# A change to a kernel

A Trainium2 kernel in raw Bass. Each change is traced through the code before it is run; then its result is given, and at the end why.

## The inputs

From the reference program:

~~~python
D_MODEL = 1024
BATCH = 1
SEQ = 128
DEPTH = 2
DEC_BATCH = 1
DEC_SEQ = 512
PAST_LEN = 128
GRID_W = 64
POOL_WINDOWS = (2, 4, 8, 16)
POOL_GROUPS = 4
POOL_GC = 128
POOL_WIDTH = POOL_GROUPS * POOL_GC
NA_HEADS = 8
NA_HEAD_DIM = 64
NA_WIDTH = NA_HEADS * NA_HEAD_DIM
NA_WIN_ROWS = 8
NA_WIN_COLS = 16
MLA_HEADS = 8
MLA_NOPE_DIM = 64
MLA_ROPE_DIM = 32
MLA_V_DIM = 64
MLA_QK_DIM = MLA_NOPE_DIM + MLA_ROPE_DIM
MLA_Q_LORA = 384
MLA_KV_LORA = 256
MLA_WIDTH = MLA_HEADS * MLA_V_DIM
N_BRANCHES = 3
BRANCH_WIDTH = 512
IN_SPLIT_SIZES = (POOL_WIDTH, NA_WIDTH, NA_WIDTH, NA_WIDTH, MLA_Q_LORA, MLA_KV_LORA, MLA_ROPE_DIM, N_BRANCHES * D_MODEL)
IN_COLS = POOL_WIDTH + 3 * NA_WIDTH + MLA_Q_LORA + MLA_KV_LORA + MLA_ROPE_DIM + N_BRANCHES * D_MODEL
N_GROUPS = 4
EXPERTS_PER_GROUP = 4
N_EXPERTS = N_GROUPS * EXPERTS_PER_GROUP
TOP_K = 2
EXPERT_FF = 256
ROPE_BASE = 10000.0
EPS = 1e-6
Q_BLOCK = 128
NEG_INF = -1e30
kernel_name = 'hybrid_diffusion_prefix_step'
~~~

The reference program's inputs, by name, type and shape:

~~~text
x_prompt: float32 [1, 128, 1024]
x_sample: float32 [1, 512, 1024]
cache_na_k: float32 [1, 2, 128, 8, 64]
cache_na_v: float32 [1, 2, 128, 8, 64]
cache_mla_ckv: float32 [1, 2, 128, 256]
cache_mla_kpe: float32 [1, 2, 128, 32]
c: float32 [1, 1024]
c_ctx: float32 [1024]
w_mod: float32 [2, 1024, 6144]
b_mod: float32 [2, 6144]
g_pre_mix: float32 [2, 1024]
g_post_mix: float32 [2, 1024]
g_pre_ffn: float32 [2, 1024]
g_post_ffn: float32 [2, 1024]
w_in: float32 [2, 1024, 5792]
w_pool: float32 [2, 4, 128, 128]
pool_scale: float32 [2, 512]
na_rpb: float32 [2, 8, 15, 31]
mla_q_norm: float32 [2, 384]
mla_w_uq: float32 [2, 384, 768]
mla_kv_norm: float32 [2, 256]
mla_w_ukv: float32 [2, 256, 1024]
w_branch: float32 [2, 3, 512, 1024]
w_out: float32 [2, 1024, 1024]
w_group_router: float32 [2, 1024, 4]
w_expert_router: float32 [2, 1024, 16]
w_exp_gate: float32 [2, 16, 1024, 256]
w_exp_up: float32 [2, 16, 1024, 256]
w_exp_down: float32 [2, 16, 256, 1024]
~~~

## The kernel

This version passes the check below. Parts that the changes do not touch are left out, as marked.

~~~python
import concourse.bass as bass
# ... lines 2 to 7 stand in the diff
AX_X = mybir.AxisListType.X
ds = bass.ds
P = 128
D = 1024
KD = D // P
N_CTX, N_LAT = 128, 512
T = N_CTX + N_LAT
TT = T // P
N_CACHE = 128
KEYS = T + N_CACHE
KT = KEYS // P
DEPTH = 2
GW = 64
ROWS = N_LAT // GW
WIN = 16
NH, HD = 8, 64
NM = NH * HD // P
RD = 32
QKD = HD + RD
QL, KVL = 384, 256
QT, KVT = QL // P, KVL // P
LOW = QL + KVL + RD
# ... lines 30 to 34 left out
FF = 256
# ... lines 36 to 39 left out
C_AT, L_AT = 8, 8 + N_CTX + 16
BLOCK = P
# ... lines 42 to 45 left out
U_AT, NQ_AT, NK_AT, NV_AT, LOW_AT, G_AT = 0, 512, 1024, 1536, 2048, 2048 + LOW
NPAIR = 3
NSLOT = 3
SLOT = 4096
LAG_PT, LAG_PV = 2, 3
def attention_steps():
    return [(h, t) for h in range(NH) for t in range(TT)]
# ... lines 53 to 56 left out
N_IN = 6
# ... lines 58 to 60 left out
        ("cnt", 0), ("mod", 10), ("mod", 11)]
def mod_before(n):
# ... lines 63 to 69 stand in the diff
        if t:
            jobs.append(("lowt", t - 1))
    jobs.append(("lowt", TT - 1))
    def attention(kind):
        units = attention_steps()
        for i in range(len(units) + LAG_PV):
# ... lines 76 to 79 left out
            if 0 <= i - LAG_PT < len(units):
                jobs.append((kind + "t", i - LAG_PT))
    attention("na")
    jobs += [("vm", t) for t in range(KT)] + [("kn", h) for h in range(NH)] + [("qm", h) for h in range(NH)]
    attention("ml")
    jobs += [("pool", g) for g in range(NM)]
# ... lines 86 to 100 stand in the diff
                     pool_scale, rpb_rows, q_norm, kv_norm, w_uq, w_ukv, w_branch, w_out, w_router,
                     w_gate, w_up, w_down, consts, zeros,
                     x_res, o_nk_t, o_nv, o_ckv_t, o_kpe):
    jobs, chunks = plan_jobs(), plan_chunks()
    PAIR_OF = {key: i % NPAIR for i, key in enumerate(jobs)}
    USE_OF = {key: i // NPAIR + 1 for i, key in enumerate(jobs)}
    SLOT_OF = {key: i % NSLOT for i, (key, _) in enumerate(chunks)}
    FILL_OF = {key: i // NSLOT + 1 for i, (key, _) in enumerate(chunks)}
    with ExitStack() as ctx:
        sems = []
        def sem(name):
            s = ctx.enter_context(nc.semaphore(name))
            sems.append(s)
# ... lines 114 to 130 stand in the diff
        router_sb = sb("router_sb", [P, KD * (NG + NE)])
        cols = sb("cols", [P, 2 * KD + NM + QT + KVT + 4])
        ids = sb("ids", [P, 64], U32)
        def view(buf, at, n, **kw):
            v = buf[:, at:at + n]
            if kw:
# ... lines 137 to 142 stand in the diff
        hb = view(pp, 0, 2 * D, a=2)
        h_t = view(hT, 0, KD * T, k=KD)
        nqT = view(r1, 0, NQ_W, m=NM)
        tb = view(r1, NQ_W, T_W, h=NH)
        nkT = view(r1, NQ_W + T_W, NK_W, m=NM)
        nv = view(r1, NQ_W + T_W + NK_W, NV_W, t=KT)
# ... lines 149 to 153 left out
        ckvT = view(low_t, QT * T, KVT * KEYS, k=KVT)
        ltm = view(low_tm, 0, 2 * LOW, a=2)
        probs = [view(pp, 0, T), view(pp, T, T), view(low_tm, 0, T)]
        probT = [view(pp, 2 * T, T), view(pp, 3 * T, T)]
        yT = [None, view(ysT, 0, NM * T, m=NM), view(ysT, NM * T, NM * T, m=NM)]
# ... lines 159 to 176 stand in the diff
        aux = [aux_na] * 4 + [aux_ml] * 2 + [view(low_tm, 0, 1024), view(low_t, 2 * D, 1024)] * 3
        modst = [st_in] * N_IN + [view(r1, tail, 512), view(pp, 2 * D, 512)] * 3
        w13 = [view(ring, (1 - s) * 6144, 4096) for s in range(2)]
        w2s = [view(ring, (1 - s) * 6144 + 4096, 2048) for s in range(2)]
        pro_w = [view(ring, i * SLOT, SLOT, k=KD) for i in range(3)] + [view(r1, 0, SLOT, k=KD)]
        pro_aux = view(r1, SLOT, 4 * 1024, a=4)
# ... lines 183 to 194 stand in the diff
            where[name] = (at, at + n)
            at += n
# ... lines 197 to 216 left out
        LG = NG + NE
# ... lines 218 to 235 left out
        src_id = [ids[:, 60:61], ids[:, 61:62]]
        src_ids = sb("src_ids", [P, NB], U32)[:, :]
# ... lines 238 to 243 stand in the diff
        h2_rows = nc.dram_tensor("h2_rows", [T, D], F32).ap()
        slot_token = nc.dram_tensor("slot_token", [NB * BLOCK, 1], U32).ap()
# ... lines 246 to 253 left out
        filled = [sem(f"filled{i}") for i in range(NPAIR)]
        freed = [sem(f"freed{i}") for i in range(NPAIR)]
        landed = [sem(f"landed{i}") for i in range(NSLOT)]
        aux_in = [sem(f"aux_in{i}") for i in range(2)]
        mod_row, bc_in, x_in = sem("mod_row"), sem("bc_in"), [sem(f"x_in{i}") for i in range(TT)]
        mod_stored = [sem(f"mod_stored{i}") for i in range(2)]
        bias_in, bias_masked, caches_in, small_in, kpe_in = (sem(n) for n in ("bias_in", "bias_masked", "caches_in", "small_in", "kpe_in"))
        pooled, pool_step, kpe_copied = (sem(n) for n in ("pooled", "pool_step", "kpe_copied"))
# ... lines 262 to 267 stand in the diff
        biased, exped, scaled, pv_done, o_freed = (sem(n) for n in ("biased", "exped", "scaled", "pv_done", "o_freed"))
        merged, x2_in, gb_in, bc2_in = sem("merged"), sem("x2_in"), sem("gb_in"), sem("bc2_in")
        x2_new, h2_ready, h2_stored = sem("x2_new"), sem("h2_ready"), sem("h2_stored")
        routed_a, routed_b, chosen, slots_ready, list_in, blocks_ready = (
            sem(n) for n in ("routed_a", "routed_b", "chosen", "slots_ready", "list_in", "blocks_ready"))
        scattered, id_ready, ran_on = sem("scattered"), sem("id_ready"), sem("ran_on")
        xg_in = [sem(f"xg_in{i}") for i in range(2)]
        picked = [sem(f"picked{i}") for i in range(TT)]
# ... lines 276 to 279 left out
        yo_stored = [sem(f"yo_stored{i}") for i in range(2)]
        mixed, x_stored, sq3, ms3, root3 = (sem(n) for n in ("mixed", "x_stored", "sq3", "ms3", "root3"))
        def pair_for(eng, key):
            if USE_OF[key] > 1:
                eng.wait_ge(freed[PAIR_OF[key]], USE_OF[key] - 1)
            return pair[PAIR_OF[key]]
        def await_job(eng, key):
            eng.wait_ge(filled[PAIR_OF[key]], USE_OF[key])
# ... lines 288 to 293 stand in the diff
        @block.sync
        def _(sp):
            sp.dma_start(cst[:, :], consts).then_inc(consts_in, 16)
            sp.dma_start(cvraw, c_t).then_inc(cv_in, 16)
            for i in range(4):
                sp.dma_start(pro_w[i], w_mod[0, :, i * 512:(i + 1) * 512].rearrange("(k p) n -> p k n", p=P)).then_inc(pro_in[i], 16)
            sp.dma_start(pro_aux[0:2], mod_aux[0, 0:4].rearrange("b r n -> r b n")).then_inc(pro_aux_in, 16)
            sp.dma_start(x_res, x0).then_inc(x_copied, 16)
            sp.wait_ge(pro_rows, 4)
            sp.dma_start(mod_rows[:, 0:4 * 512].rearrange("r (b n) -> r b n", b=4), pro_st[0:2]).then_inc(pro_stored, 16)
            with sp.Fori(0, DEPTH) as L:
                def src(key):
# ... lines 306 to 311 left out
                    if kind in ("u", "nq", "nk", "nv"):
                        c0 = {"u": U_AT, "nq": NQ_AT, "nk": NK_AT, "nv": NV_AT}[kind]
                        return wl[:, :, c0:c0 + 512]
                    if kind == "low":
                        c0 = LOW_AT + key[1] * (LOW // 2)
# ... lines 317 to 321 left out
                    if kind == "gate":
                        c0 = G_AT + key[2] * D + key[1] * 512
# ... lines 324 to 337 left out
                sp.wait_ge(pro_stored, 16)
                for g in range(2):
                    for i, c0 in enumerate((D, 0)):
                        sp.dma_start(bc1[g][:, i, :], mod_rows[g:g + 1, c0:c0 + D].partition_broadcast(P)).then_inc(bc_in, 16)
                sp.wait_ge(x_in[TT - 1], 16)
                h2_out = h2_rows.rearrange("(t p) d -> p t d", p=P)
# ... lines 344 to 350 stand in the diff
                        n = key[1]
# ... lines 352 to 363 stand in the diff
                    k, n = s.shape[1], s.shape[2]
                    dst = view(ring, SLOT_OF[key] * SLOT, k * n, k=k)
                    sp.dma_start(dst, s).then_inc(landed[SLOT_OF[key]], 16)
                for t in range(TT):
                    sp.wait_ge(h2_ready, t + 1)
                    sp.dma_start(h2_out[:, t, :], h2[:, t, :]).then_inc(h2_stored, 16)
                sp.wait_ge(scattered, 32 * TT)
# ... lines 371 to 397 left out
        def _(act):
# ... lines 399 to 401 left out
            with act.Fori(0, DEPTH) as L:
                def layer(t):
                    return t[ds(L, 1)]
                steps = [0]
                def chain(ins):
                    ins.then_inc(act_step, 1)
                    steps[0] += 1
                    act.wait_ge(act_step, steps[0])
                for t in range(TT):
                    act.dma_start(xt[:, t, :], x_res[t * P:(t + 1) * P, :]).then_inc(x_in[t], 16)
                act.dma_start(cols[:, 2 * KD:2 * KD + NM], layer(pool_scale).rearrange("a p n -> p (a n)")).then_inc(small_in, 16)
                act.dma_start(lown[:, 0:QT], layer(q_norm).rearrange("a p n -> p (a n)")).then_inc(small_in, 16)
# ... lines 414 to 419 stand in the diff
                                         ACT.Square, accum_out=ss[:, t:t + 1]).then_inc(sq_ready, 1)
                    act.wait_ge(ms_ready, t + 1)
                    nc.scalar.activation(rs[:, t:t + 1], rs[:, t:t + 1], ACT.Sqrt).then_inc(root_ready, 1)
# ... lines 423 to 448 stand in the diff
                                         accum_out=ss2[:, 2 * t:2 * t + 1])
                    nc.scalar.activation(pp[:, QL:QL + KVL], ps[:, LMID + QL:LMID + QL + KVL], ACT.Square,
                                         accum_out=ss2[:, 2 * t + 1:2 * t + 2]).then_inc(low_sq, 1)
                    if t >= 2:
                        await_job(act, ("lowt", t - 2))
# ... lines 454 to 463 left out
                units = attention_steps()
                def attention(kind, base):
                    for i in range(len(units) + LAG_PV):
# ... lines 467 to 473 left out
                        if i < len(units):
# ... lines 475 to 480 left out
                            else:
# ... lines 482 to 484 left out
                                nc.scalar.activation(probs[i % 3][:, 0:n], ps[:, MID:MID + n], ACT.Exp,
                                                     bias=negms[i % 3], scale=1.0 if kind == "na" else QKD ** -0.5,
                                                     accum_out=rsums[i % 3])\
                                    .then_inc(freed[PAIR_OF[(kind + "s", i)]], 1)
                attention("na", 0)
                act.wait_ge(caches_out, 48)
                for t in range(KT):
                    ps = await_job(act, ("vm", t))
                    nc.scalar.copy(vm[:, t, :], ps[:, 0:512]).then_inc(freed[PAIR_OF[("vm", t)]], 1)
                for h in range(NH):
# ... lines 495 to 506 stand in the diff
                    ps = await_job(act, ("gate", m, n))
                    if i >= 2:
# ... lines 509 to 515 stand in the diff
                def tail_transposed(t):
                    ps = await_job(act, ("ht", t))
                    if t >= 2:
                        await_job(act, ("lg", t - 2))
                    nc.scalar.copy(h2T[:, t % 2, :], ps[:, :]).then_inc(freed[PAIR_OF[("ht", t)]], 1)
# ... lines 521 to 523 left out
                for t in range(TT):
                    ps = await_job(act, ("y", t))
                    if t >= 2:
                        act.wait_ge(x2_new, t - 1)
                    nc.scalar.activation(yb[:, t % 2, :], ps[:, :], ACT.Square, accum_out=ss[:, t:t + 1]).then_inc(sq3, 1)
                    root(t, 2 * t + 1)
# ... lines 530 to 536 stand in the diff
                        tail_transposed(t - 1)
                tail_transposed(TT - 1)
# ... lines 539 to 542 left out
                await_mod_stored(act, N_IN)
# ... lines 544 to 576 left out
        def _(dve):
# ... lines 578 to 588 left out
            with dve.Fori(0, DEPTH) as L:
# ... lines 590 to 594 left out
                def mod_rows_of(n):
                    ps = await_job(dve, ("mod", n))
                    dve.wait_ge(aux_in[n % 2], 16 * (n // 2 + 1))
                    if mod_before(n) is not None:
                        await_mod_stored(dve, mod_before(n))
                    one = 1.0 if MODS[n][0] // 2 in (1, 4) else 0.0
                    V.scalar_tensor_tensor(out=modst[n][0:2], in0=ps[0:2, 0:512], scalar=one, in1=aux[n][0:2, 0:512],
# ... lines 602 to 607 stand in the diff
                    dve.wait_ge(root_ready, t + 1)
                    link(V.reciprocal(rstd[:, t:t + 1], rs[:, t:t + 1]))
# ... lines 610 to 613 left out
                    if t >= 2:
                        await_job(dve, ("xt", t - 2))
# ... lines 616 to 630 stand in the diff
                    tok = slice(t * P, (t + 1) * P)
                    V.tensor_tensor(cqT[:, :, tok], ps[:, 0:QL].rearrange("p (k c) -> p k c", k=QT),
                                    lown[:, 0:QT].unsqueeze(2).to_broadcast([P, QT, P]), ALU.mult)
                    V.tensor_tensor(ckvT[:, :, tok], ps[:, QL:QL + KVL].rearrange("p (k c) -> p k c", k=KVT),
                                    lown[:, QT:QT + KVT].unsqueeze(2).to_broadcast([P, KVT, P]), ALU.mult)
                    V.tensor_copy(kpeT[HD:QKD, tok], ps[HD:QKD, QL + KVL:QL + KVL + P])\
                        .then_inc(freed[PAIR_OF[("lowt", t)]], 1)
                dve.wait_ge(small_in, 80)
                for t in range(TT):
# ... lines 640 to 648 left out
                    last = V.tensor_scalar(tm[:, QL:QL + KVL], tm[:, QL:QL + KVL], rstd2[:, 2 * t + 1:2 * t + 2],
                                           None, ALU.mult)
                    if t:
# ... lines 652 to 658 left out
                        last = V.tensor_tensor(kp, kp, rot, ALU.add)
# ... lines 660 to 663 left out
                units = attention_steps()
# ... lines 665 to 714 left out
                for h in range(NH):
# ... lines 716 to 719 left out
                    V.tensor_tensor(qT[HD:QKD, h, N_CTX:T], ps[HD:QKD, lat], const("rope")[HD:QKD], ALU.mult)
                    V.tensor_tensor(swapped[HD:QKD], ps[QKD:P, lat], const("rope")[QKD:P], ALU.mult)\
                        .then_inc(freed[PAIR_OF[("qm", h)]], 1)
                    await_read(dve, ("qm", h))
                    V.tensor_tensor(qT[HD:QKD, h, N_CTX:T], qT[HD:QKD, h, N_CTX:T], swapped[HD:QKD], ALU.add)\
# ... lines 725 to 730 stand in the diff
                    out = mergedT[:, m, :] if n == 0 else prod[:, i % 2, :]
                    V.tensor_tensor(out, ps[:, MID:MID + T], sig[:, i % 2, :], ALU.mult)\
                        .then_inc(freed[PAIR_OF[("branch", m, n)]], 1)
                    if n:
                        await_read(dve, ("branch", m, n))
# ... lines 736 to 741 stand in the diff
                    dve.wait_ge(root3, count)
                    link(V.reciprocal(rstd[:, t:t + 1], rs[:, t:t + 1]))
                def logits(t):
                    ps = await_job(dve, ("lg", t))
                    V.tensor_copy(lg[:, t, :], ps[:, 0:LG]).then_inc(freed[PAIR_OF[("lg", t)]], 1)
                dve.wait_ge(gb_in, 32)
                dve.wait_ge(x2_in, 16)
# ... lines 749 to 819 left out
                for t in range(TT):
                    last = V.scalar_tensor_tensor(out=slots[:, t, :], in0=blk_start, scalar=float(BLOCK),
# ... lines 822 to 880 left out
        def _(pool):
            G = nc.gpsimd
            G.memset(src_ids, 0).then_inc(ids_zeroed, 1)
            pool.wait_ge(ids_zeroed, 1)
# ... lines 885 to 891 stand in the diff
                pool.dma_start(full[b], zeros).then_inc(rows_zeroed, 16)
            pool.wait_ge(consts_in, 16)
            with pool.Fori(0, DEPTH) as L:
                steps = [0]
                def link(ins):
# ... lines 897 to 908 stand in the diff
                    link(G.tensor_tensor(sum_a[:, 1:PADT], u[:, 0:PADT - 1], u[:, 1:PADT], ALU.add))
                    cur, nxt, lo, hi = sum_a, sum_b, 1, PADT
                    for d in (1, 2, 4)[:g]:
                        link(G.tensor_tensor(nxt[:, lo + d:hi - d], cur[:, lo:hi - 2 * d], cur[:, lo + 2 * d:hi], ALU.add))
                        cur, nxt, lo, hi = nxt, cur, lo + d, hi - d
                    link(G.tensor_scalar(nxt[:, C_AT:L_AT + N_LAT], cur[:, C_AT:L_AT + N_LAT], 1.0 / w, None, ALU.mult))
                    for i, (a, b) in enumerate(((C_AT, L_AT), (C_AT + N_CTX - 8, L_AT + N_LAT - 8))):
                        for c in (a, b):
                            ins = G.tensor_tensor(nxt[:, c:c + 8], nxt[:, c:c + 8], edge[:, g, i, :], ALU.mult)
                    link(ins)
                    G.tensor_tensor(u[:, C_AT:L_AT + N_LAT], nxt[:, C_AT:L_AT + N_LAT], u[:, C_AT:L_AT + N_LAT],
                                    ALU.subtract).then_inc(pooled, 1)
                    pool.wait_ge(pooled, g + 1)
                await_job(pool, ("vm", 0))
                await_read(pool, ("lowt", TT - 1))
# ... lines 924 to 929 stand in the diff
                                            tok_ids[:, i % TT:i % TT + 1], None).then_inc(scattered, 16)
                pool.wait_ge(list_in, 16)
# ... lines 932 to 959 left out
        def _(pe):
            pe.wait_ge(cv_ready, 1)
            pe.wait_ge(consts_in, 16)
            for i in range(4):
                pe.wait_ge(pro_in[i], 16)
                for k in range(KD):
                    last = nc.tensor.matmul(pair[i // 2][0:2, (i % 2) * 512:(i % 2 + 1) * 512], cvec[:, k, :],
# ... lines 967 to 969 left out
            with pe.Fori(0, DEPTH) as L:
                def chunk(key, k, n):
                    pe.wait_ge(landed[SLOT_OF[key]], 16 * FILL_OF[key])
                    return view(ring, SLOT_OF[key] * SLOT, k * n, k=k)
                def mm(out, lhsT, rhs, first, last):
                    return nc.tensor.matmul(out, lhsT, rhs, start=first, stop=last, skip_group_check=True)
                def channels(key, w, c0, kt, rhs, width, at_, rows=P):
                    ps = pair_for(pe, key)
                    half = width // 2
                    for j in range(2):
                        for k in range(kt):
# ... lines 981 to 986 stand in the diff
                        for k in range(kt):
                            last = mm(ps[:, a:a + n], lhs[:, k, t * P:(t + 1) * P], w[:, k, :], k == 0, k == kt - 1)
                    last.then_inc(filled[PAIR_OF[key]], 1)
                def turned(key, pieces):
                    ps = pair_for(pe, key)
                    for s, a in pieces:
                        last = nc.tensor.transpose(ps[0:s.shape[1], a:a + P], s, ident)
                    last.then_inc(filled[PAIR_OF[key]], 1)
                def modulate(n):
                    w = chunk(("mod", n), KD, 512)
                    ps = pair_for(pe, ("mod", n))
                    for k in range(KD):
                        last = mm(ps[0:2, 0:512], cvec[:, k, :], w[:, k, :], k == 0, k == KD - 1)
                    last.then_inc(filled[PAIR_OF[("mod", n)]], 1)
# ... lines 1001 to 1019 stand in the diff
                    tm = ltm[:, t % 2, :]
                    pieces = [(tm[:, k * P:(k + 1) * P], k * P) for k in range(QT + KVT)]
                    pieces.append((tm[:, QL + KVL - HD:LOW], QL + KVL))
                    turned(("lowt", t), pieces)
# ... lines 1024 to 1028 left out
                units = attention_steps()
                def attention(kind, base):
                    n_pairs = NM * (kind == "ml")
                    def scores(i):
# ... lines 1033 to 1039 left out
                        if t == 0:
                            last = mm(ps[:, MID:MID + P], q, k[:, 0:P], True, True)
                        else:
                            for j in range(2):
                                last = mm(ps[:, MID + j * (T // 2):MID + (j + 1) * (T // 2)], q,
                                          k[:, P + j * (T // 2):P + (j + 1) * (T // 2)], True, True)
                        last.then_inc(filled[PAIR_OF[(kind + "s", i)]], 1)
                    def transposes(i):
# ... lines 1048 to 1050 left out
                        for j in range(n):
                            last = nc.tensor.transpose(ps[:, j * P:(j + 1) * P], probs[i % 3][:, j * P:(j + 1) * P], ident)
                        last.then_inc(filled[PAIR_OF[(kind + "t", i)]], 1)
                    def values(i):
# ... lines 1055 to 1061 left out
                        for j, kt in enumerate(keys):
                            last = mm(opair[p0:p0 + HD, t * P:(t + 1) * P], v[:, kt, h * HD:(h + 1) * HD],
# ... lines 1064 to 1092 left out
                for g in range(NM):
                    ps = pair_for(pe, ("pool", g))
                    wg = wpool_sb[:, g * P:(g + 1) * P]
                    mm(ps[:, 1024 - T:512], wg, u_pad[:, g, C_AT:C_AT + N_CTX], True, True)
                    mm(ps[:, 512:1024], wg, u_pad[:, g, L_AT:L_AT + N_LAT], True, True)\
# ... lines 1098 to 1106 stand in the diff
                        pe.wait_ge(o_freed, 2 * NM)
                    channels(("branch", m, n), wb, (m % 4) * P, NM, yT[n], T, MID)
                pe.wait_ge(merged, KD)
                wa, wb = chunk(("out", 0), KD, 512), chunk(("out", 1), KD, 512)
# ... lines 1111 to 1115 left out
                def tail_logits(t):
                    await_read(pe, ("ht", t))
                    ps = pair_for(pe, ("lg", t))
                    for k in range(KD):
                        last = mm(ps[:, 0:LG], h2T[:, t % 2, k * P:(k + 1) * P], router_sb[:, k * LG:(k + 1) * LG],
# ... lines 1121 to 1140 left out
                def gathered(b, s, rnd):
                    pe.wait_ge(xg_in[s], rnd * 16 + 16)
                    pe.wait_ge(t_freed, b + 1)
                    for k in range(KD):
                        last = nc.tensor.transpose(pair[0][:, k * P:(k + 1) * P], xg[:, s, k * P:(k + 1) * P], ident)
                    last.then_inc(t_filled, 1)
                def up(b, s, rnd):
# ... lines 1148 to 1150 left out
                    for j in range(2 * FT):
                        w = w13[s][:, (j // FT) * 2048:(j // FT + 1) * 2048].rearrange("p (k f) -> p k f", k=KD)
                        for k in range(KD):
                            last = mm(pair[1][:, s * 512 + j * P:s * 512 + (j + 1) * P],
# ... lines 1155 to 1157 left out
                def down(b, s, rnd):
# ... lines 1159 to 1162 left out
                    for j in range(2):
                        for k in range(FT):
                            last = mm(out[:, j * 512:(j + 1) * 512], hid[:, s, k * P:(k + 1) * P],
# ... lines 1166 to 1222 left out
    c0 = np.clip(np.arange(GW) - WIN // 2, 0, GW - WIN)
# ... lines 1224 to 1263 left out
~~~

## The check

Each version is built for the chip and then run in the instruction-level simulator with its race detector on. The run must end, and the outputs must be finite and agree with the reference within bounds. A version can fail by a data race, a semaphore race, a deadlock, NaN or inf, wrong values, a read of memory that it has not written, or a refusal by the build. The simulator fills memory that was never written with NaN and refuses most reads of bytes that still belong to an earlier tile.

## Change 1, to the kernel above

~~~diff
--- before.py
+++ after.py
@@ -2,6 +2,7 @@
 from concourse import mybir
 from contextlib import ExitStack
 F32 = mybir.dt.float32
+F32R = mybir.dt.float32r
 U32 = mybir.dt.uint32
 ALU = mybir.AluOpType
 ACT = mybir.ActivationFunctionType
@@ -63,7 +64,7 @@
     return n - 1 if n < N_IN else n - 2 if n >= N_IN + 2 else None
 def plan_jobs():
     jobs = [("xt", t) for t in range(TT)]
-    jobs += [("nk", m) for m in range(NM)] + [("nv", t) for t in range(TT)]
+    jobs += [("nk", m) for m in range(NM)] + [("nv", a, t) for a in range(2) for t in range(TT)]
     jobs += [("nq", m) for m in range(NM)] + [("u", m) for m in range(NM)]
     for t in range(TT):
         jobs.append(("low", t))
@@ -86,15 +87,20 @@
     for m, n in MERGE:
         jobs += [("gate", m, n), ("branch", m, n)]
     return jobs + TAIL
+HALVES = [(("nk",), a, ("nk", 2 * a + 1)) for a in range(2)] + [(("nv",), a, ("nv", a, TT - 1)) for a in range(2)]
+HALVES += [((kind,), a, (kind, 2 * a + 1)) for kind in ("nq", "u") for a in range(2)]
+N_WIN = len(HALVES)
+HALVES += [(("gate", c, n), a, ("gate", 4 * c + 2 * a + 1, n)) for c in range(2) for n in range(3) for a in range(2)]
+HALF_OF = {(key, a): i for i, (key, a, _) in enumerate(HALVES)}
 def plan_chunks():
     def mods(a, b):
         return [(("mod", n), ("mod", n)) for n in range(a, b)]
-    chunks = [(("nk",), ("nk", NM - 1)), (("nv",), ("nv", TT - 1)), (("nq",), ("nq", NM - 1)), (("u",), ("u", NM - 1))]
+    chunks = [((kind,), None) for kind in ("nk", "nv", "nq", "u")]
     chunks += [(("low", 0), ("low", TT - 1)), (("low", 1), ("low", TT - 1))]
     chunks += mods(0, 4) + [(("ukv",), ("kn", NH - 1)), (("uq",), ("qm", NH - 1))] + mods(4, N_IN)
     for c in range(2):
         for n in range(3):
-            chunks += [(("gate", c, n), ("gate", 4 * c + 3, n)), (("branch", c, n), ("branch", 4 * c + 3, n))]
+            chunks += [(("gate", c, n), None), (("branch", c, n), ("branch", 4 * c + 3, n))]
     chunks += [(("out", 0), ("y", TT - 1)), (("out", 1), ("y", TT - 1))] + mods(N_IN, NMOD)
     return chunks
 def bass_hybrid_step(nc, x0, k_cache_t, v_cache, ckv_cache_t, kpe_cache_t, c_t, mod_aux, w_mod, w_in, w_pool,
@@ -114,17 +120,21 @@
             return s
         def sb(name, shape, dt=F32):
             return ctx.enter_context(nc.sbuf_tensor(name, shape, dt))
+        def twins(name, n):
+            with nc.sbuf_tensor(name + "_r", [P, n], F32R) as as_r:
+                pass
+            return sb(name, [P, n]), as_r
         ring = sb("ring", [P, NSLOT * SLOT])
         hT = sb("hT", [P, KD * T])
-        ysT = sb("ysT", [P, 2 * NM * T])
+        ysT, ysT_r = twins("ysT", 2 * NM * T)
         NQ_W, T_W, NK_W, NV_W = NM * T, NH * DR * GW, NM * KEYS, KT * 512
         R1_W = NQ_W + T_W + NK_W + NV_W
-        r1 = sb("r1", [P, R1_W])
-        pp = sb("pp", [P, 4 * T])
-        low_t = sb("low_t", [P, QT * T + KVT * KEYS])
-        low_tm = sb("low_tm", [P, 2 * LOW])
+        r1, r1_r = twins("r1", R1_W)
+        PART = KD * 256
+        mid, mid_r = twins("mid", 4 * PART)
+        LOW_W = QT * T + KVT * KEYS
+        assert LOW_W + KEYS + 2 * LOW + 4 * T <= 4 * PART
         u_sb = sb("u_sb", [P, NM * PADT])
-        kpeT = sb("kpeT", [P, KEYS])
         cst = sb("cst", [P, consts.shape[1]])
         small = sb("small", [P, 1000])
         wpool_sb = sb("wpool_sb", [P, NM * P])
@@ -137,6 +147,14 @@
                 (name, size), = kw.items()
                 v = v.rearrange(f"p ({name} z) -> p {name} z", **{name: size})
             return v
+        low_t = view(mid, 0, LOW_W)
+        kpeT = view(mid, LOW_W, KEYS)
+        low_tm = view(mid, LOW_W + KEYS, 2 * LOW)
+        pp = view(mid, LOW_W + KEYS + 2 * LOW, 4 * T)
+        w_high = [view(mid_r, 2 * i * PART, PART, k=KD) for i in range(2)]
+        w_low = [view(mid_r, (2 * i + 1) * PART, PART, k=KD) for i in range(2)]
+        h_high, h_low = view(ysT_r, 0, TT * D, t=TT), view(r1_r, NQ_W, TT * D, t=TT)
+        g_high, g_low = view(r1_r, 0, KD * T, k=KD), view(r1_r, KD * T, KD * T, k=KD)
         xt = view(ysT, 0, TT * D, t=TT)
         bc1 = [view(u_sb, 0, 2 * D, a=2),
                view(r1, NQ_W + T_W + NK_W, 2 * D, a=2)]
@@ -159,18 +177,18 @@
         u_pad = view(u_sb, 0, NM * PADT, m=NM)
         sum_a = view(ysT, NM * T, PADT)
         sum_b = view(ysT, NM * T + PADT, PADT)
-        mergedT = view(r1, 0, KD * T, k=KD)
-        yT[0] = view(r1, KD * T, NM * T, m=NM)
-        sig = view(r1, (KD + NM) * T, 2 * T, a=2)
-        prod = view(r1, (KD + NM + 2) * T, 2 * T, a=2)
-        x2 = view(r1, (KD + NM + 4) * T, TT * D, t=TT)
-        assert (KD + NM + 4) * T + TT * D <= R1_W
+        mergedT = view(hT, 0, KD * T, k=KD)
+        yT[0] = view(r1, 2 * KD * T, NM * T, m=NM)
+        sig = view(r1, (2 * KD + NM) * T, 2 * T, a=2)
+        prod = view(r1, (2 * KD + NM + 2) * T, 2 * T, a=2)
+        x2 = view(r1, KD * T, TT * D, t=TT)
         gb1 = view(u_sb, 0, 2 * D, a=2)
-        bc2 = view(hT, 0, 4 * D, a=4)
+        bc2 = view(r1, 0, 4 * D, a=4)
         yb = view(pp, 0, 2 * D, a=2)
         h2 = view(ysT, 0, TT * D, t=TT)
         h2T = view(low_t, 0, 2 * D, a=2)
-        tail = (KD + NM + 4) * T + TT * D
+        squares = view(r1, 4 * D, D)
+        tail = (2 * KD + NM + 4) * T
         assert NH * T + NH * KEYS + KT * 512 + 1024 <= R1_W and tail + 512 <= R1_W
         aux_na, aux_ml = view(ysT, NM * T + 2 * PADT, 1024), view(r1, R1_W - 1024, 1024)
         st_in = view(low_tm, T, 512)
@@ -183,12 +201,12 @@
         pro_st = view(r1, 2 * SLOT, 4 * 512, a=4)
         xg = view(r1, 0, 2 * D, a=2)
         xgT = view(r1, 2 * D, 2 * D, a=2)
-        yo = view(r1, 4 * D, 2 * D, a=2)
-        sil = view(r1, 6 * D, 2 * FF, a=2)
-        hid = view(r1, 6 * D + 2 * FF, 2 * FF, a=2)
+        yo = view(r1, 10 * D, 2 * D, a=2)
+        sil = view(r1, 12 * D, 2 * FF, a=2)
+        hid = view(r1, 12 * D + 2 * FF, 2 * FF, a=2)
         gb2 = view(u_sb, 0, 2 * D, a=2)
-        picks = [view(ysT, 2 * t * D, 2 * D, a=2) if t < 2 else view(r1, 2 * (t - 2) * D, 2 * D, a=2) for t in range(TT)]
-        assert 6 * D + 4 * FF <= (KD + NM + 4) * T
+        picks = [view(ysT, 2 * t * D, 2 * D, a=2) if t < 2 else view(r1, (0, 2, 10)[t - 2] * D, 2 * D, a=2) for t in range(TT)]
+        assert 10 * D >= 2 * KD * T and 12 * D + 4 * FF <= R1_W
         at = 0
         where = {}
         for name, n in CONST_COLS:
@@ -238,6 +256,7 @@
         pair = [ctx.enter_context(nc.psum_tensor(f"pair{i}", [P, 1024], F32)) for i in range(NPAIR)]
         opair = ctx.enter_context(nc.psum_tensor("opair", [P, 1024], F32))
         MID = 512 - T // 2
+        TMID = 512 - 2 * P
         KMID = 512 - KEYS // 2
         LMID = 512 - LOW // 2
         mod_rows = nc.dram_tensor("mod_rows", [2, MOD], F32).ap()
@@ -262,6 +281,8 @@
         dve_step, act_step = sem("dve_step"), sem("act_step")
         ms_ready, root_ready = sem("ms_ready"), sem("root_ready")
         sq_ready, h_ready = sem("sq_ready"), sem("h_ready")
+        high_ready, parts_ready, h_high_ready, h_parts_ready, g_high_ready, g_parts_ready = (
+            sem(n) for n in ("high_ready", "parts_ready", "h_high_ready", "h_parts_ready", "g_high_ready", "g_parts_ready"))
         low_sq, low_ms, low_root, low_scaled = sem("low_sq"), sem("low_ms"), sem("low_root"), sem("low_scaled")
         caches_out, kpe_out = sem("caches_out"), sem("kpe_out")
         q_ready = sem("q_ready")
@@ -288,6 +309,10 @@
             return pair[PAIR_OF[key]]
         def await_read(eng, key):
             eng.wait_ge(freed[PAIR_OF[key]], USE_OF[key])
+        def half_source(eng, i):
+            key, a, _ = HALVES[i]
+            eng.wait_ge(landed[SLOT_OF[key]], 16 * FILL_OF[key])
+            return view(ring, SLOT_OF[key] * SLOT, SLOT, k=KD)[:, :, a * 256:(a + 1) * 256]
         def await_mod_stored(eng, n):
             eng.wait_ge(mod_stored[n % 2], 16 * (n // 2 + 1))
         block = ctx.enter_context(nc.Block())
@@ -344,7 +369,10 @@
                 for i, (key, _) in enumerate(chunks):
                     if i >= NSLOT:
                         before, last_reader = chunks[i - NSLOT]
-                        await_job(sp, last_reader)
+                        if last_reader is None:
+                            sp.wait_ge(parts_ready, HALF_OF[(before, 1)] + 1)
+                        else:
+                            await_job(sp, last_reader)
                         if before[0] == "mod":
                             store_mods(before[1])
                     if key[0] == "mod":
@@ -352,12 +380,14 @@
                         j, ahead = MODS[n]
                         if mod_before(n) is not None:
                             store_mods(mod_before(n))
+                        if n == 0:
+                            await_job(sp, ("u", NM - 1))
                         if n == 4:
                             sp.wait_ge(o_freed, NM)
                         if n == N_IN:
                             store_mods(n - 1)
                             await_mod_stored(sp, n - 1)
-                            await_job(sp, ("pool", NM - 1))
+                            await_job(sp, ("gate", KD - 1, 2))
                         sp.dma_start(aux[n][0:2], mod_aux[ds((L + ahead) % DEPTH, 1)][:, j:j + 1].rearrange("a b r n -> (a b r) n"))\
                             .then_inc(aux_in[n % 2], 16)
                     s = src(key)
@@ -414,6 +444,11 @@
                 act.dma_start(lown[:, QT:QT + KVT], layer(kv_norm).rearrange("a p n -> p (a n)")).then_inc(small_in, 16)
                 act.dma_start(view(wpool_sb, 0, NM * P, g=NM), layer(w_pool).rearrange("a g c d -> c (a g) d")).then_inc(small_in, 16)
                 act.dma_start(view(router_sb, 0, KD * LG, k=KD), layer(w_router).rearrange("a (k p) n -> p (a k) n", p=P)).then_inc(small_in, 16)
+                def split_high(i):
+                    if i >= 2:
+                        await_job(act, HALVES[i - 2][2])
+                    w = half_source(act, i)
+                    nc.scalar.copy(w_high[i % 2], w).then_inc(high_ready, 1)
                 for t in range(TT):
                     act.wait_ge(x_in[t], 16)
                     nc.scalar.activation(hT[:, t * D:(t + 1) * D], xt[:, t, :],
@@ -423,26 +458,37 @@
                 act.wait_ge(pro_stored, 16)
                 act.dma_start(nkT[:, :, T:KEYS], layer(k_cache_t).rearrange("a (m p) t -> p (a m) t", p=P)).then_inc(caches_in, 16)
                 act.dma_start(nv[:, KT - 1, :], layer(v_cache).rearrange("a p n -> p (a n)")).then_inc(caches_in, 16)
+                for t in range(TT):
+                    ps = await_job(act, ("xt", t))
+                    nc.scalar.copy(h_high[:, t, :], ps[:, :]).then_inc(h_high_ready, 1)
+                    nc.scalar.copy(h_t[:, :, t * P:(t + 1) * P], ps[:, :].rearrange("p (k c) -> p k c", k=KD))\
+                        .then_inc(freed[PAIR_OF[("xt", t)]], 1)
+                    if t == 2:
+                        split_high(0)
+                split_high(1)
+                for m in range(NM):
+                    ps = await_job(act, ("nk", m))
+                    nc.scalar.copy(nkT[:, m, 0:T], ps[:, TMID:TMID + T]).then_inc(freed[PAIR_OF[("nk", m)]], 1)
+                    if m % 2:
+                        split_high(2 + m // 2)
+                await_read(act, ("nk", NM - 1))
+                act.dma_start(layer(o_nk_t).rearrange("a (m p) t -> p (a m) t", p=P), nkT[:, :, 0:N_CTX]).then_inc(caches_out, 16)
+                split_high(4)
+                split_high(5)
+                await_read(act, ("nv", 1, 0))
+                act.dma_start(layer(o_nv).rearrange("a p n -> p (a n)"), nv[:, 0, :]).then_inc(caches_out, 16)
+                for m in range(NM):
+                    ps = await_job(act, ("nq", m))
+                    nc.scalar.mul(nqT[:, m, :], ps[:, TMID:TMID + T], HD ** -0.5).then_inc(freed[PAIR_OF[("nq", m)]], 1)
+                    if m % 2:
+                        split_high(6 + m // 2)
+                await_job(act, ("u", NM - 1))
                 act.dma_start(ckvT[:, :, T:KEYS], layer(ckv_cache_t).rearrange("a (k p) t -> p (a k) t", p=P)).then_inc(caches_in, 16)
                 act.dma_start(kpeT[HD:QKD, T:KEYS], layer(kpe_cache_t).rearrange("a p t -> p (a t)")).then_inc(caches_in, 16)
                 tr = layer(rpb_rows).rearrange("a q h r c -> q (a h) r c")
                 tb4 = tb.rearrange("p h (r c) -> p h r c", c=GW)
                 act.dma_start(tb4[0:GW], tr[:, :, 1:1 + DR, :]).then_inc(bias_in, 16)
                 act.dma_start(tb4[GW:P], tr[:, :, 0:DR, :]).then_inc(bias_in, 16)
-                for t in range(TT):
-                    ps = await_job(act, ("xt", t))
-                    nc.scalar.copy(h_t[:, :, t * P:(t + 1) * P], ps[:, :].rearrange("p (k c) -> p k c", k=KD))\
-                        .then_inc(freed[PAIR_OF[("xt", t)]], 1)
-                for m in range(NM):
-                    ps = await_job(act, ("nk", m))
-                    nc.scalar.copy(nkT[:, m, 0:T], ps[:, MID:MID + T]).then_inc(freed[PAIR_OF[("nk", m)]], 1)
-                await_read(act, ("nk", NM - 1))
-                act.dma_start(layer(o_nk_t).rearrange("a (m p) t -> p (a m) t", p=P), nkT[:, :, 0:N_CTX]).then_inc(caches_out, 16)
-                await_read(act, ("nv", 0))
-                act.dma_start(layer(o_nv).rearrange("a p n -> p (a n)"), nv[:, 0, :]).then_inc(caches_out, 16)
-                for m in range(NM):
-                    ps = await_job(act, ("nq", m))
-                    nc.scalar.mul(nqT[:, m, :], ps[:, MID:MID + T], HD ** -0.5).then_inc(freed[PAIR_OF[("nq", m)]], 1)
                 for t in range(TT):
                     ps = await_job(act, ("low", t))
                     nc.scalar.activation(pp[:, 0:QL], ps[:, LMID:LMID + QL], ACT.Square,
@@ -495,12 +541,14 @@
                     ps = await_job(act, ("kn", h))
                     nc.scalar.copy(kT[0:HD, h, :], ps[0:HD, KMID:KMID + KEYS]).then_inc(freed[PAIR_OF[("kn", h)]], 1)
                 attention("ml", len(units))
+                split_high(N_WIN)
+                act.wait_ge(pv_done, 2 * len(units))
+                for n in (N_IN - 2, N_IN - 1):
+                    await_mod_stored(act, n)
+                split_high(N_WIN + 1)
                 for g in range(NM):
                     ps = await_job(act, ("pool", g))
                     nc.scalar.mul(yT[0][:, g, :], ps[:, 1024 - T:1024], psc[:, g:g + 1]).then_inc(freed[PAIR_OF[("pool", g)]], 1)
-                for n in (N_IN - 2, N_IN - 1):
-                    await_mod_stored(act, n)
-                act.dma_start(x2, x_res.rearrange("(t p) d -> p t d", p=P)).then_inc(x2_in, 16)
                 for g in range(2):
                     act.dma_start(gb1[:, g, :], mod_rows[g:g + 1, 2 * D:3 * D].partition_broadcast(P)).then_inc(gb_in, 16)
                 for i, (m, n) in enumerate(MERGE):
@@ -509,7 +557,10 @@
                         await_read(act, ("branch", *MERGE[i - 2]))
                     nc.scalar.activation(sig[:, i % 2, :], ps[:, MID:MID + T], ACT.Sigmoid)\
                         .then_inc(freed[PAIR_OF[("gate", m, n)]], 1)
+                    if i % 2 and N_WIN + 2 + i // 2 < len(HALVES):
+                        split_high(N_WIN + 2 + i // 2)
                 await_job(act, ("gate", KD - 1, 2))
+                act.dma_start(x2, x_res.rearrange("(t p) d -> p t d", p=P)).then_inc(x2_in, 16)
                 for g in range(2):
                     act.dma_start(bc2[:, 2 * g, :], mod_rows[g:g + 1, 4 * D:5 * D].partition_broadcast(P)).then_inc(bc2_in, 16)
                     act.dma_start(bc2[:, 2 * g + 1, :], mod_rows[g:g + 1, 3 * D:4 * D].partition_broadcast(P)).then_inc(bc2_in, 16)
@@ -530,7 +581,7 @@
                     act.wait_ge(x2_new, t + 1)
                     if t >= 1:
                         act.wait_ge(sq3, 2 * t)
-                    nc.scalar.activation(hT[:, 4 * D:5 * D], x2[:, t, :], ACT.Square,
+                    nc.scalar.activation(squares, x2[:, t, :], ACT.Square,
                                          accum_out=ss[:, t:t + 1]).then_inc(sq3, 1)
                     root(t, 2 * t + 2)
                     if t:
@@ -602,6 +653,10 @@
                                            op0=ALU.add, op1=ALU.add).then_inc(freed[PAIR_OF[("mod", n)]], 1)
                     await_read(dve, ("mod", n))
                     V.tensor_tensor(modst[n][0:2], modst[n][0:2], aux[n][0:2, 512:1024], ALU.mult).then_inc(mod_row, 1)
+                def split_low(i):
+                    dve.wait_ge(high_ready, i + 1)
+                    w = half_source(dve, i)
+                    V.tensor_tensor(w_low[i % 2], w, w_high[i % 2], ALU.subtract).then_inc(parts_ready, 1)
                 for t in range(TT):
                     dve.wait_ge(sq_ready, t + 1)
                     V.tensor_scalar(rs[:, t:t + 1], ss[:, t:t + 1], 1.0 / D, EPS, ALU.mult, ALU.add).then_inc(ms_ready, 1)
@@ -616,15 +671,21 @@
                     link(V.scalar_tensor_tensor(out=hb[:, t % 2, :], in0=xt[:, t, :], scalar=rstd[:, t:t + 1],
                                                 in1=rows[:, 0, :], op0=ALU.mult, op1=ALU.mult))
                     V.tensor_tensor(hb[:, t % 2, :], hb[:, t % 2, :], rows[:, 1, :], ALU.add).then_inc(h_ready, 1)
-                for t in range(TT):
-                    ps = await_job(dve, ("nv", t))
-                    V.tensor_copy(nv[:, t, :], ps[:, 0:512]).then_inc(freed[PAIR_OF[("nv", t)]], 1)
+                for i in range(4):
+                    split_low(i)
+                for a in range(2):
+                    for t in range(TT):
+                        ps = await_job(dve, ("nv", a, t))
+                        V.tensor_copy(nv[:, t, a * 256:(a + 1) * 256], ps[:, 0:256]).then_inc(freed[PAIR_OF[("nv", a, t)]], 1)
+                    split_low(4 + a)
+                for i in range(6, N_WIN):
+                    split_low(i)
                 for a, b in ((0, C_AT), (C_AT + N_CTX, L_AT), (L_AT + N_LAT, PADT)):
                     V.memset(u_pad[:, :, a:b], 0.0)
                 for m in range(NM):
                     ps = await_job(dve, ("u", m))
-                    V.tensor_copy(u_pad[:, m, C_AT:C_AT + N_CTX], ps[:, MID:MID + N_CTX])
-                    V.tensor_copy(u_pad[:, m, L_AT:L_AT + N_LAT], ps[:, MID + N_CTX:MID + T])\
+                    V.tensor_copy(u_pad[:, m, C_AT:C_AT + N_CTX], ps[:, TMID:TMID + N_CTX])
+                    V.tensor_copy(u_pad[:, m, L_AT:L_AT + N_LAT], ps[:, TMID + N_CTX:TMID + T])\
                         .then_inc(freed[PAIR_OF[("u", m)]], 1)
                 def low_transposed(t):
                     ps = await_job(dve, ("lowt", t))
@@ -725,6 +786,9 @@
                         .then_inc(q_ready, 1)
                     dve.wait_ge(q_ready, h + 1)
                 attention("ml", len(units))
+                for i in range(N_WIN, N_WIN + 2):
+                    split_low(i)
+                dve.wait_ge(g_parts_ready, KD)
                 for i, (m, n) in enumerate(MERGE):
                     ps = await_job(dve, ("branch", m, n))
                     await_read(dve, ("gate", m, n))
@@ -736,6 +800,8 @@
                         ins = V.tensor_tensor(mergedT[:, m, :], mergedT[:, m, :], prod[:, i % 2, :], ALU.add)
                         if n == 2:
                             ins.then_inc(merged, 1)
+                    if i % 2 and N_WIN + 2 + i // 2 < len(HALVES):
+                        split_low(N_WIN + 2 + i // 2)
                 def inverse_root(t, count):
                     dve.wait_ge(sq3, count)
                     V.tensor_scalar(rs[:, t:t + 1], ss[:, t:t + 1], 1.0 / D, EPS, ALU.mult, ALU.add).then_inc(ms3, 1)
@@ -885,7 +951,7 @@
             with nc.allow_non_contiguous_dma(reason="four-byte rows"):
                 pool.dma_start(slot_token.rearrange("(b p) o -> p (b o)", p=P), src_ids).then_inc(list_zeroed, 16)
             pool.wait_ge(list_zeroed, 16)
-            await_job(pool, ("nk", 0))
+            await_job(pool, ("xt", 0))
             full = expert_out.rearrange("(b p) d -> b p d", p=P)
             least = 2 * T // BLOCK
             for b in range(least, NB):
@@ -897,12 +963,17 @@
                     ins.then_inc(pool_step, 1)
                     steps[0] += 1
                     pool.wait_ge(pool_step, steps[0])
+                for t in range(TT):
+                    pool.wait_ge(h_high_ready, t + 1)
+                    await_read(pool, ("xt", t))
+                    G.tensor_tensor(h_low[:, t, :].rearrange("p (k c) -> p k c", k=KD), h_t[:, :, t * P:(t + 1) * P],
+                                    h_high[:, t, :].rearrange("p (k c) -> p k c", k=KD), ALU.subtract)\
+                        .then_inc(h_parts_ready, 1)
                 pool.wait_ge(bias_in, 32)
                 tbr = r1[:, NQ_W:NQ_W + T_W].rearrange("p (r c) -> p r c", c=GW)
                 G.tensor_tensor(tbr, tbr, const("mask").unsqueeze(1).to_broadcast([P, NH * DR, GW]), ALU.add)\
                     .then_inc(bias_masked, 1)
                 await_read(pool, ("u", NM - 1))
-                await_job(pool, ("xt", TT - 1))
                 edge = const("edge").rearrange("p (g a b) -> p g a b", g=NM, a=2)
                 for g, w in enumerate(POOL_W):
                     u = u_pad[:, g, :]
@@ -924,6 +995,12 @@
                 pool.wait_ge(caches_in, 64)
                 for h in range(NH):
                     G.tensor_copy(kT[HD:QKD, h, :], kpeT[HD:QKD, :]).then_inc(kpe_copied, 1)
+                await_job(pool, ("mls", len(attention_steps()) - 1))
+                for k in range(KD):
+                    G.tensor_copy(g_high[:, k, :], h_t[:, k, :]).then_inc(g_high_ready, 1)
+                for k in range(KD):
+                    pool.wait_ge(g_high_ready, k + 1)
+                    G.tensor_tensor(g_low[:, k, :], h_t[:, k, :], g_high[:, k, :], ALU.subtract).then_inc(g_parts_ready, 1)
                 pool.wait_ge(slots_ready, 1)
                 for i in range(2 * TT):
                     pool.indirect_dma_start(slot_token, bass.IndirectOffsetOnAxis(ap=slot_ids[:, i:i + 1], axis=0),
@@ -981,6 +1058,22 @@
                             last = mm(ps[0:rows, at_ + j * half:at_ + (j + 1) * half], w[:, k, c0:c0 + rows],
                                       rhs[:, k, j * half:(j + 1) * half], k == 0, k == kt - 1)
                     last.then_inc(filled[PAIR_OF[key]], 1)
+                def three_products(out, w_parts, x_parts, first, last):
+                    for j, (a, b) in enumerate(((0, 0), (0, 1), (1, 0))):
+                        ins = mm(out, w_parts[a], x_parts[b], first and j == 0, last and j == 2)
+                    return ins
+                by_tile = [(TMID + 128 * a, 128 * (b - a), lambda k, a=a, b=b: [x[:, a:b, k * P:(k + 1) * P] for x in (h_high, h_low)])
+                           for a, b in ((0, 2), (2, TT))]
+                by_channel = [(MID + a, T // 2, lambda k, a=a: [x[:, k, a:a + T // 2] for x in (g_high, g_low)])
+                              for a in (0, T // 2)]
+                def channels_split(key, i, c0, pieces):
+                    pe.wait_ge(parts_ready, i + 1)
+                    ps = pair_for(pe, key)
+                    for a, n, parts_at in pieces:
+                        for k in range(KD):
+                            w = [x[i % 2][:, k, c0:c0 + P] for x in (w_high, w_low)]
+                            last = three_products(ps[:, a:a + n], w, parts_at(k), k == 0, k == KD - 1)
+                    last.then_inc(filled[PAIR_OF[key]], 1)
                 def tokens(key, parts, kt, lhs, t):
                     ps = pair_for(pe, key)
                     for w, a, n in parts:
@@ -1001,19 +1094,22 @@
                 for t in range(TT):
                     pe.wait_ge(h_ready, t + 1)
                     turned(("xt", t), [(hb[:, t % 2, k * P:(k + 1) * P], k * P) for k in range(KD)])
+                pe.wait_ge(h_parts_ready, TT)
+                for m in range(NM):
+                    channels_split(("nk", m), m // 2, m % 2 * P, by_tile)
+                for a in range(2):
+                    pe.wait_ge(parts_ready, 3 + a)
+                    for t in range(TT):
+                        ps = pair_for(pe, ("nv", a, t))
+                        for k in range(KD):
+                            last = three_products(ps[:, 0:256], [x[:, t, k * P:(k + 1) * P] for x in (h_high, h_low)],
+                                                  [x[a][:, k, :] for x in (w_high, w_low)], k == 0, k == KD - 1)
+                        last.then_inc(filled[PAIR_OF[("nv", a, t)]], 1)
+                for m in range(NM):
+                    channels_split(("nq", m), 4 + m // 2, m % 2 * P, by_tile)
+                for m in range(NM):
+                    channels_split(("u", m), 6 + m // 2, m % 2 * P, by_tile)
                 await_read(pe, ("xt", TT - 1))
-                w = chunk(("nk",), KD, 512)
-                for m in range(NM):
-                    channels(("nk", m), w, m * P, KD, h_t, T, MID)
-                w = chunk(("nv",), KD, 512)
-                for t in range(TT):
-                    tokens(("nv", t), [(w, 0, 512)], KD, h_t, t)
-                w = chunk(("nq",), KD, 512)
-                for m in range(NM):
-                    channels(("nq", m), w, m * P, KD, h_t, T, MID)
-                w = chunk(("u",), KD, 512)
-                for m in range(NM):
-                    channels(("u", m), w, m * P, KD, h_t, T, MID)
                 wa, wb = chunk(("low", 0), KD, LOW // 2), chunk(("low", 1), KD, LOW // 2)
                 def low_transposes(t):
                     pe.wait_ge(low_scaled, t + 1)
@@ -1098,9 +1194,10 @@
                         .then_inc(filled[PAIR_OF[("pool", g)]], 1)
                 for m, n in MERGE:
                     if m % 4 == 0:
-                        wg = chunk(("gate", m // 4, n), KD, 512)
                         wb = chunk(("branch", m // 4, n), NM, 512)
-                    channels(("gate", m, n), wg, (m % 4) * P, KD, h_t, T, MID)
+                    if n == 0 and m == 0:
+                        pe.wait_ge(g_parts_ready, KD)
+                    channels_split(("gate", m, n), HALF_OF[(("gate", m // 4, n), m % 4 // 2)], m % 2 * P, by_channel)
                     if n == 0 and m == 0:
                         await_read(pe, ("pool", NM - 1))
                     if n == 2 and m == 0:
~~~

### Trace

1. The diff in order.
- Names: `F32R`; jobs `("nv", a, t)`; `HALVES`, `N_WIN` = 8, `HALF_OF`; chunks with reader `None`.
- Memory: `twins` gives float32 and float32r handles for `ysT`, `r1` and `mid`. `mid` holds `low_t`, `kpeT`, `low_tm`, `pp` and four weight parts. `mergedT` moves to `hT`; `yT[0]`, `sig`, `prod`, `x2`, `bc2`, `squares`, `yo`, `sil`, `hid`, `picks` move in `r1`.
- PSUM offset `TMID` = 256; six semaphores; `half_source`.
- SP: waits `parts_ready`, `("u", 3)`, `("gate", 7, 2)`.
- ACT: `split_high`, `h_high` copies, later cache and bias DMAs, later `x2` load.
- DVE: `split_low`, half-width `nv`. Pool: `h_low`, `g_high`, `g_low`. PE: three products per k.

2. Sizes. `LOW_W` = 3*640 + 2*768 = 3456; kpeT 3456..4224, low_tm 4224..5568, pp 5568..8128, below 4*PART = 8192. The removed tensors held 8128 floats, so growth is 256 bytes per partition. `twins` closes its first handle before `sb` allocates the same size, so both name the same bytes. The constants' width is left out, so no total is formed.

3. PSUM. The `by_tile` pieces are 256..512 and 512..896: one bank each, 256 and 384 columns. The `by_channel` pieces are 192..512 and 512..832. `nv` uses 0..256. Each piece starts with `k == 0` and j == 0 in its own bank, so `start` clears no open group. The readers use `ps[:, TMID:TMID + T]` for nk and nq, and TMID, TMID+128 for u. The gate's sigmoid keeps MID. This closes.

4. Operands. Both sides of each new matmul are float32r views, written through float32r views by ACT, DVE or Pool. Pool touches only SBUF: `h_low` reads `h_t` and `h_high`, not `ps`. `h_high[:, t, :]` has layout (k c), so `x[:, a:b, k * P:(k + 1) * P]` is the contraction block k for tokens a..b. The products hh, hl, lh drop only low*low. Parity: nv uses `x[a]`, halves 2 and 3; gate halves are 8 + 6c + 2n + a, parity a. Closed.

5. Do `h_high` and `xt` clash, both being ysT 0..5120? ACT writes row t after `await_job(act, ("xt", t))`. PE filled that after `h_ready` t+1, when DVE had finished with `xt[:, t]`, and ACT's own Square read came earlier. Closed. `h_low` is r1 2560..7680, written after the same chain, so prologue readers of r1 are past. It must end before nkT at 2560 + T_W. `DR` is left out; `tail + 512 <= R1_W` reads 15872 <= 2560 + T_W + 6144, so T_W >= 7168 and nkT starts at 9728 or later.

6. Does a weight part hit `hb` (5568..7616)? `split_high(0)` at t == 2 writes 0..2048, free. `split_high(1)`, 4096..6144, follows the wait on xt 4, so PE has read every `hb`. `split_low(1)` waits `high_ready` 2, behind the same event. `split_high(i)` waits for the last reader of half i-2, and `split_low(i)` inherits that through `high_ready`. Closed.

7. Window phase by hand. Chunks nk, nv, nq take slots 0, 1, 2. Chunk u waits `parts_ready` >= 2, low0 >= 4, low1 >= 6, mod0 >= 8. ACT makes halves 0 and 1 around xt, 2 and 3 after nk 1 and nk 3, then 4 (waits `("nv", 0, 4)`) and 5 (waits `("nv", 1, 4)`). DVE does lows 0..3, nv a=0, low 4, nv a=1, low 5. The nv a=0 evacuations need no later ACT half, so half 4 is reachable; PE's nv a=1 needs `parts_ready` 4, already met. Halves 6 and 7 follow nq 1 and nq 3. No cycle.

8. Pool formerly waited on `("nk", 0)` before the loop. nk 0 now needs `h_parts_ready` 5, which Pool itself supplies, so that wait would lock; the diff changes it to `("xt", 0)`, which needs no Pool work. Pool's removed wait for xt 4 before `sum_a` is covered by `await_read(pool, ("u", NM - 1))`: PE has finished with `h_high` by then. The bias DMA over `h_low` and the ckv and kpe cache DMAs over the parts follow `await_job(act, ("u", NM - 1))`. `aux_na` over `h_high` follows SP's same wait. `caches_in` still totals 64.

9. Gate inputs. `g_high` is r1 0..5120 over qT; `g_low` is 5120..10240 over kT (5120..11264). Pool waits for the last `mls` job, filled after every score on PE; the Trainium skill's TensorE page says matmuls complete in program order. `vm` is 11264..14336 and now lies under `yT[0]` (10240..12800) and `sig` (12800..14080). ACT waits `pv_done` 80 before writing `yT[0]`. `prod` (14080..15360) is written after a branch job, later on PE. `mergedT` over `h_t` waits `g_parts_ready` 8. Closed.

10. Parts over attention data. Half 8's high, 0..2048, covers cqT and the start of ckvT, whose PE readers precede the last score; the three cache stores ended at `caches_out` 48. Half 9's high, 4096..6144, covers the probabilities and `st_in` (4864..5376): `pv_done` 80 and `await_mod_stored` for 4 and 5 precede it. Half 8's low, 2048..4096, covers kpeT from 3456. Pool's copies precede the scores. The kpe store has its own semaphore `kpe_out`, and the lines that issue and await it are left out. This stays open.

11. Gate phase. i = 1 makes half 10 after gate (1, 0), last reader of half 8. Its source gate(0,1), chunk 16 in slot 1, waits only for mod5. Middle, i = 5: half 12, source gate(0,2) in slot 0, waits for branch (3, 0), which is i = 3. i = 9: half 14 waits for branch (3, 1), i = 7. Last, i = 19 makes half 19; i = 21 is stopped by `len(HALVES)` = 20. Each half is used two merge steps or more later, and slot reuse waits for `parts_ready`, behind both readers. No cycle.

12. Tail. `x2` (5120..10240), `bc2` (0..4096) and `squares` (4096..5120) follow gate (7, 2). SP waits for the same job before tail aux rows enter `mid`. `xg` and `xgT` sit over `bc2`, but the gather needs routing of all h2, made after `bc2` was read. `picks[4]` lies on `yo`, as before, at 10D. `tail` = 15360 clears `prod`; `hid` ends at 13312. `h2T`, `yb` (5568..7616) and tail staging (7616..8128) are disjoint.

13. Weighing. No printed line gives a fault. The riskiest new accesses are `yT[0]` over `vm`, closed by `act.wait_ge(pv_done, 2 * len(units))`, and `mergedT` over `h_t`, closed by `dve.wait_ge(g_parts_ready, KD)`. What remains is the `kpe_out` order, a possible data race that the printed lines do not settle. The forecast is a pass.

Verdict before the run: it passes the check (chance of passing: 72 in 100).

### Result

The version passed the check.

## Why change 1 passed

A near version failed with a data race:

~~~text
RaceCondition: Single-core race (core 0)
WRITE(mid_r) without proper synchronization with prior op READ(mid) that updates mod_stored1 to 48, but this WRITE only waited on mod_stored1 >= 32. The prior op is SDMA packets on HWDGE queue of SP (qSPDynamicHW) engines 0,1 (#40 on engine 0).
Prior Instruction I-214 :  SP DMACopy wait:S[mod_row]>=6 out=[dt.float32@mod_rows_set+4608:[[6144, 2], [1, 512]]] in=[dt.float32@mid_set+4864:[[8192, 2], [1, 512]]] queue=qSPDynamicHW mode=Copy oob_is_err=True cce_op=AluOpType.bypass single_packet=False ant_dge_precooked=True  update:S[mod_stored1]+=16
[cut]
~~~

From that version to this one:

~~~diff
--- before.py
+++ after.py
@@ -544,10 +544,10 @@
                 split_high(N_WIN)
                 act.wait_ge(pv_done, 2 * len(units))
+                for n in (N_IN - 2, N_IN - 1):
+                    await_mod_stored(act, n)
                 split_high(N_WIN + 1)
                 for g in range(NM):
                     ps = await_job(act, ("pool", g))
                     nc.scalar.mul(yT[0][:, g, :], ps[:, 1024 - T:1024], psc[:, g:g + 1]).then_inc(freed[PAIR_OF[("pool", g)]], 1)
-                for n in (N_IN - 2, N_IN - 1):
-                    await_mod_stored(act, n)
                 for g in range(2):
                     act.dma_start(gb1[:, g, :], mod_rows[g:g + 1, 2 * D:3 * D].partition_broadcast(P)).then_inc(gb_in, 16)
~~~

The place that could most easily have broken is `split_high(N_WIN + 1)`, half 9. It writes `w_high[1]`, floats 4096 to 6144 of `mid`. The staging row `st_in` is `view(low_tm, T, 512)`, and `low_tm` starts at 3456 + 768 = 4224, so it occupies 4864 to 5376, inside that range.

The near version's message names this pair. SP's DMA reads `mid_set+4864` for 512 floats and raises `mod_stored1` to 48, while the `mid_r` write had only waited for 32. By `16 * (n // 2 + 1)`, 48 on `mod_stored[1]` is row n = 5 and 32 is row 3. In that version the loop over `(N_IN - 2, N_IN - 1)` stood after the pool copies, too late for half 9. Here `await_mod_stored(act, n)` runs before it, so ACT waits for 48 on both semaphores.

`act.wait_ge(pv_done, 2 * len(units))` stood before the split in both versions. It orders the attention readers and does not wait for SP's store. The deciding rule comes from the message: an engine's overwrite must be synchronized with the completion of the reading DMA, here by ACT's wait for the value that this completion reaches, 48 on `mod_stored1`. The Trainium skill's DMA page agrees that only the full increment shows a DMA has finished.

The trace in hindsight. Step 10 decided it: it places `st_in` at 4864..5376 under half 9's high part and closes it with `await_mod_stored` for 4 and 5, the very wait the near version had too late. Step 13 ranks `yT[0]` over `vm` and `mergedT` over `h_t` as riskiest, while the failing neighbour was the pair in step 10. The doubt over `kpe_out` rested on left-out lines; the pass settles it for the simulator, and a chip run is not run. Step 11 relies on the order of `MERGE`, which is left out, and step 12 on unprinted routing lines for `xg` over `bc2`. The third store behind `caches_out` 48 in step 10 is also unprinted.

To carry over. When separate buffers are folded into one and a new writer covers a DMA's staging row, compute the float ranges and check that the writer waits, before its first write, for the completion value of the last store from that row, besides the compute readers.
